# A change to a kernel

A Trainium2 kernel in raw Bass. Each change is traced through the code before it is run; then its result is given, and at the end why.

## The inputs

From the reference program:

~~~python
D_MODEL = 1024
BATCH = 1
SEQ = 512
DEPTH = 1
HEAD_DIM = 64
N_HEADS = D_MODEL // HEAD_DIM
N_HEADS_A = N_HEADS // 2
N_HEADS_B = N_HEADS - N_HEADS_A
DILATED_CONFIGS = ((128, 1), (512, 4), (2048, 16))
BLOCK = 128
KV_RANK = D_MODEL // 8
IDX_HEADS = 8
IDX_DIM = 64
IDX_SCALE = (IDX_HEADS * IDX_DIM) ** -0.5
TOPK_MAX = 256
D_FF = -(-8 * D_MODEL // (3 * 256)) * 256
EPS = 1e-6
SPLITS = (N_HEADS_A * HEAD_DIM, N_HEADS_A * HEAD_DIM, N_HEADS_A * HEAD_DIM,
          N_HEADS_B * HEAD_DIM, KV_RANK,
          IDX_HEADS * IDX_DIM, IDX_DIM, IDX_HEADS)
D_IN = sum(SPLITS)
D_MIX = 2 * D_MODEL
D_CONV = D_MIX // 2
D_LRU = D_MIX - D_CONV
CONV_GROUPS = 8
LRU_HEADS = 8
LRU_HEAD_DIM = D_LRU // LRU_HEADS
CONV_KERNEL = 31
SHORT_CONV = 4
LRU_C = 8.0
D_IN_2 = 3 * D_CONV + 2 * D_LRU
_drawn_inputs = setup_inputs
def setup_inputs(seed=0):
    out = dict(first_inputs(seed))
    for name, value in second_inputs(seed + 1).items():
        if name != "x":
            out[name + "_2"] = value
    return out
def setup_inputs(seed=0):
    import zlib
    import numpy as np
    out = dict(_drawn_inputs(seed))
    spreads = {}
    factors = {'b_ada': 3.321,
     'g_attn': 3.475,
     'kv_norm_g': 8.0,
     'g_ffn': 8.0,
     'dw_b_2': 6.475,
     'cln_g_2': 3.789,
     'cln_b_2': 8.0,
     'pw2_b_2': 7.011,
     'br_2': 46.048,
     'bi_2': 8.0}
    for name, (base, spread) in spreads.items():
        noise = np.random.default_rng([zlib.crc32(name.encode()), seed]).standard_normal(out[name].shape)
        drawn = base * np.exp(spread * noise) if base else spread * noise
        out[name] = __import__('jax').numpy.asarray(drawn.astype(out[name].dtype))
    for name, factor in factors.items():
        out[name] = (out[name] * factor).astype(out[name].dtype)
    return out
~~~

## The kernel

This version passes the check below. Parts that the changes do not touch are left out, as marked.

~~~python
from contextlib import ExitStack
import concourse.bass as bass
from concourse import mybir
F32 = mybir.dt.float32
F32R = mybir.dt.float32r
ALU = mybir.AluOpType
ACT = mybir.ActivationFunctionType
P = 128
T = 512
TT = T // P
D = 1024
KD = D // P
D_FF = 2816
KF = D_FF // P
HD = 64
# ... lines 16 to 19 left out
NCOL = 256
CONV = 31
SHORT = 4
# ... lines 23 to 29 stand in the diff
C_DOWN = C_GU + 2 * (D_FF // NCOL)
C_IN2 = C_DOWN + 12
C_LRU = C_IN2 + 20
C_PW2 = C_LRU + 4
C_OUT2 = C_PW2 + 4
C_END = C_OUT2 + 4
# ... lines 36 to 42 left out
ADA_PE = list(range(0, ADA_FIRST, 2))
# ... lines 44 to 50 stand in the diff
TAPS_A, TAPS_B = (10, 10, 10, 10), (10, 10, 10, 18)
VECS = [("b_ada", 48), ("mod_b_2", 24), ("g_attn", 8), ("g_ffn", 8), ("g_final", 8), ("norm_g_2", 8),
        ("final_g_2", 8), ("cln_g_2", 8), ("cln_b_2", 8), ("pw2_b_2", 8), ("sc_b_2", 8), ("dw_b_2", 8),
        ("br_2", 8), ("bi_2", 8), ("lam_2", 8), ("sc_w_2", 32), ("pad", 48), ("dw_w_2", 248)]
VROW = {}
_at = 0
for _name, _n in VECS:
    VROW[_name] = _at
    _at += _n
NVEC_DMAS = len(VECS) - 1 + 1
def build(nc, a, out):
    with ExitStack() as ctx:
        offset = [nc.sbuf_base + (-nc.sbuf_base) % 64]
        def fixed(name, shape, dt=F32, at=None):
            n = 4
            for s in shape[1:]:
                n *= s
            if at is None:
                at = offset[0]
                offset[0] += (n + 63) // 64 * 64
                assert offset[0] <= nc.sbuf_usable_end, (name, offset[0])
            return nc.alloc_sbuf_tensor_at(name, shape, dt, offset=at), at
        def sem(name):
            return ctx.enter_context(nc.semaphore(name))
        xT, _ = fixed("xT", [P, KD, T])
        act_hi, at_hi = fixed("act_hi", [P, KD, T], F32R)
        act_lo, at_lo = fixed("act_lo", [P, KD, T], F32R)
        w_stage = [fixed(f"w_stage{b}", [P, KD, NCOL])[0] for b in range(2)]
        w_hi = [fixed(f"w_hi{b}", [P, KD, NCOL], F32R)[0] for b in range(2)]
        w_lo = [fixed(f"w_lo{b}", [P, KD, NCOL], F32R)[0] for b in range(2)]
        tmp = [fixed(f"tmp{b}", [P, T])[0] for b in range(4)]
        rstd, _ = fixed("rstd", [P, T])
        ident, _ = fixed("ident_sb", [P, P])
        ones, _ = fixed("ones", [P, P])
        vcol, _ = fixed("vcol", [P, 512])
        mod, _ = fixed("mod", [P, 72])
        scale1, _ = fixed("scale1", [P, 4, KD])
        c_sb, _ = fixed("c_sb", [P, 2, KD])
        c_act, _ = fixed("c_act", [P, 2, KD])
# ... lines 90 to 96 stand in the diff
        ckv_ss, _ = fixed("ckv_ss", [P, 3, TT])
        region = offset[0]
        dist, _ = fixed("dist_sb", [P, T])
        maskA, _ = fixed("maskA_sb", [P, T])
        causal, _ = fixed("causal_sb", [P, 2, P])
# ... lines 102 to 105 left out
        va, _ = fixed("va", [P, TT, T])
        qbT, _ = fixed("qbT", [P, 4, T])
        x_nat, _ = fixed("x_nat", [P, TT, D], at=at_qa)
# ... lines 109 to 111 left out
        probs = tmp[2:4] + [fixed(f"probs{b}", [P, T], at=at_score + 2048 * b)[0] for b in range(2)]
        top8 = [None] + [fixed(f"top8_{i}", [P, 8])[0] for i in range(1, TT)]
        qiT, at_qi = fixed("qiT", [P, 4, T])
# ... lines 115 to 117 left out
        ckv, at_ckv = fixed("ckv", [P, TT, P])
        ckvT, _ = fixed("ckvT", [P, T])
        wuk, _ = fixed("wuk", [P, 4, P])
# ... lines 121 to 126 left out
        kvg, _ = fixed("kvg", [P, P])
        wiT, _ = fixed("wiT", [P, T], at=at_comb[0])
        vrow, _ = fixed("vrow", [P, 4, P], at=at_wuv)
        first_end = offset[0]
        offset[0] = region
        ff_hi, _ = fixed("ff_hi", [P, KF, T], F32R)
        ff_lo, _ = fixed("ff_lo", [P, KF, T], F32R)
        ada2_stage, _ = fixed("ada2_stage", [P, KD, NCOL])
        ada2_acc, _ = fixed("ada2_acc", [P, NCOL])
# ... lines 136 to 138 left out
        conv, at_conv = fixed("conv", [P, KD, T])
        lgate, at_lgate = fixed("lgate", [P, KD, T])
        cgate, _ = fixed("cgate", [P, KD, T])
        wr, _ = fixed("wr_sb", [P, 8, P])
        wi, _ = fixed("wi2_sb", [P, 8, P])
        decay = [fixed(f"decay{m}", [P, T])[0] for m in range(2)]
        hidden = [fixed("hidden0", [P, T])[0], rstd]
        lru_hi, _ = fixed("lru_hi", [P, KD, T], F32R, at=at_lgate)
        lru_lo, _ = fixed("lru_lo", [P, KD, PADL + 1 + T], F32R, at=at_l)
        ln_hi, _ = fixed("ln_hi", [P, KD, T], F32R, at=at_v)
        ln_lo, _ = fixed("ln_lo", [P, KD, T], F32R, at=at_conv)
        o_nat, _ = fixed("o_nat", [P, TT, D], at=at_v)
        bank = [ctx.enter_context(nc.psum_tensor(f"bank{b}", [P, 512], F32)) for b in range(8)]
        def col(name, j):
            c = VROW[name] + j
            return vcol[:, c:c + 1]
        def modc(j):
            return mod[:, j:j + 1]
        SH1, SC1, GA1, SH2, SC2, GA2, SH3, SC3, GA3 = (KD * j for j in range(9))
# ... lines 158 to 166 left out
        s_lo = sem("w_lo_ready")
        s_wused = sem("w_used")
# ... lines 169 to 172 left out
        s_adaacc = sem("ada_acc_ready")
        s_adamm = sem("ada_acc_used")
        s_mod = sem("mod_ready")
        s_set = sem("dve_set")
# ... lines 177 to 179 left out
        s_xt = sem("x_turned")
# ... lines 181 to 187 stand in the diff
        s_ahi = sem("act_hi_ready")
        s_alo = sem("act_lo_ready")
        s_acc = sem("in_acc_ready")
        s_free = sem("in_acc_free")
# ... lines 192 to 210 left out
        s_pt = sem("probsT_ready")
# ... lines 212 to 218 left out
        s_racc = sem("residual_acc_ready")
        s_res = sem("residual_added")
        s_guacc = sem("gu_acc_ready")
        s_silu = sem("silu_ready")
# ... lines 223 to 228 stand in the diff
        s_v = sem("v_ready")
        s_gate = sem("gates_copied")
        s_conv = sem("conv_step")
# ... lines 232 to 243 left out
        s_scan = sem("scan_done")
        s_lhi = sem("lru_hi_ready")
        s_llo = sem("lru_lo_ready")
        s_mean = sem("mean_sum")
        s_mu = sem("mean_ready")
        s_cen = sem("centred")
        s_lnu = sem("ln_scaled")
# ... lines 251 to 431 left out
        def _(pe):
            def chunk_ready(n):
                pe.wait_ge(s_lo, n + 1)
            def normed_parts(j, k):
                pe.wait_ge(s_alo, KD * j + k + 1)
            def tile(dst, b, cols, n_k, rhs_hi, rhs_lo, first=True, last=True, wait=None):
                for k in range(n_k):
                    if wait:
                        wait(k)
                    wh, wl = w_hi[b][:, k, cols], w_lo[b][:, k, cols]
                    pe.matmul(dst, wh, rhs_hi(k), start=(first and k == 0), stop=False)
# ... lines 443 to 448 stand in the diff
                    if wait:
                        wait(k)
                    ah, al = act_hi[:, k, ts], act_lo[:, k, ts]
                    pe.matmul(dst, ah, w_hi[b][:, k, cols], start=(k == 0), stop=False)
                    pe.matmul(dst, ah, w_lo[b][:, k, cols], start=False, stop=False)
                    mm = pe.matmul(dst, al, w_hi[b][:, k, cols], start=False, stop=(k == KD - 1))
                return mm
# ... lines 456 to 462 left out
            for k in range(KD):
                if k >= 4:
                    pe.wait_ge(s_xTr, k - 3)
# ... lines 466 to 479 stand in the diff
                for m in range(2):
                    mm = pe.matmul(bank[7][:, 2 * c + m:2 * c + m + 1],
# ... lines 482 to 502 left out
            def acc_bank():
                if t_acc[0] >= 4:
                    pe.wait_ge(s_free, t_acc[0] - 3 + (t_acc[0] - 4 >= 5))
                b = bank[t_acc[0] % 4]
                t_acc[0] += 1
                return b
# ... lines 509 to 524 left out
            def ada_next(count):
                for _ in range(count):
                    ada_products(ada_at[0])
                    ada_at[0] += 1
            for n in range(N_IN):
# ... lines 530 to 547 stand in the diff
                                          ident[HD:HD + 8, HD:HD + 8])
                    mm.then_inc(s_wiT, 1)
# ... lines 550 to 567 left out
            pe.wait_ge(s_free, N_IN_TILES + 1)
# ... lines 569 to 575 stand in the diff
                    pe.wait_ge(s_qlT, h)
# ... lines 577 to 589 left out
                pe.matmul(bank[4 + s % 2][:, 0:n], lhs, rhs, start=True, stop=True).then_inc(s_s, 1)
# ... lines 591 to 600 stand in the diff
                g = s // TT
                pe.wait_ge(s_pt, s + 1)
# ... lines 603 to 657 left out
            RES = [0]
            def residual(n0, rhs_hi, rhs_lo, groups=((0, KD),)):
                r0 = RES[0]
                RES[0] += KD
                def waits(j, t):
                    pe.wait_ge(s_res, j * 4 + (r0 + t - 3))
                if r0:
                    project(n0, 2, s_racc, rhs_hi, rhs_lo, waits, groups, pairs=2)
                else:
                    n = 0
                    for t in range(KD):
                        b = (n0 + n) % 2
                        if t % 2 == 0:
                            pe.wait_ge(s_lo, n0 + n + 1)
                        if t >= 4:
                            pe.wait_ge(s_res, t - 3)
# ... lines 674 to 709 stand in the diff
                pe.wait_ge(s_lo, n + 1)
# ... lines 711 to 736 left out
            for t in range(KD):
                residual_tile(C_LRU, t, lambda k: lru_hi[:, k, :], lambda k: lru_lo[:, k, 0:T],
# ... lines 739 to 752 stand in the diff
                    b = (C_PW2 + q) % 2
                    pe.wait_ge(s_lo, j * 2 + (C_PW2 + q + 1))
                    for m in range(2):
                        pe.wait_ge(s_res, 3 * KD - 3 + 2 * q + m)
                        pe.wait_ge(s_yc, j * 4 + (2 * q + m + 1))
                        tile(bank[2 * q + m][:], b, slice(m * P, (m + 1) * P), KD,
                             lambda k: ln_hi[:, k, :], lambda k: ln_lo[:, k, :],
                             wait=(lambda k: pe.wait_ge(s_lnlo, k + 1)) if (q, m) == (0, 0) else None).then_inc((s_pacc, s_wused)[m], 1)
            for t in range(KD):
# ... lines 762 to 769 stand in the diff
# ... lines 770 to 776 left out
        def _(act):
            def hi_part(n, b, half):
                act.wait_ge(s_stage[b], half * 16 + 16)
                if not isinstance(n, int) or n >= 2:
                    act.wait_ge(s_wused, n - 1)
                nc.scalar.activation(w_hi[b][:], w_stage[b][:], ACT.Copy).then_inc(s_hi, 1)
# ... lines 783 to 785 left out
            nc.scalar.activation(vcol[:, 0:208], bank[4][:, 0:208], ACT.Copy).then_inc(s_vcol, 1)
            nc.scalar.activation(vcol[:, 256:504], bank[4][:, 256:504], ACT.Copy).then_inc(s_vcol, 1)
# ... lines 788 to 809 stand in the diff
                splits[0] += 1
# ... lines 811 to 817 stand in the diff
            act_hi_parts(SH1)
            tiles = [0]
# ... lines 820 to 826 left out
            def take(n, last, dst, src, scale=1.0):
                t = tiles[0]
                arrived(n, last)
                i = nc.scalar.activation(dst, src(bank[t % 4]), ACT.Copy, scale=scale)
                tiles[0] += 1
                return i
            whole = lambda b: b[:]
            pairs = list(enumerate(PAIRS))
            def relus():
                for _ in range(PAIRS_PER_TILE):
# ... lines 837 to 843 left out
# ... lines 844 to 854 stand in the diff
                    arrived(n, True)
                    nc.scalar.activation(kiT[0:HD, :], bank[t % 4][0:HD, :], ACT.Copy)
# ... lines 857 to 869 left out
                else:
                    for m in range(2):
# ... lines 872 to 875 left out
                        else:
                            take(n, m == 1, kaT[:, 2 * (n - 7) + m, :], whole).then_inc(s_free, 1)
# ... lines 878 to 884 stand in the diff
# ... lines 885 to 889 left out
            def turned(s):
# ... lines 891 to 893 left out
# ... lines 894 to 900 stand in the diff
# ... lines 901 to 918 left out
                if s >= 8 and s - 8 < n_items and ITEMS[s - 8][0] == "B" and ITEMS[s - 8][2] == TT - 1:
                    h = ITEMS[s - 8][1]
                    half = slice(HD * (h % 2), HD * (h % 2) + HD)
                    act.wait_ge(s_uv, h + 1)
                    nc.scalar.activation(act_hi[half, 4 + h // 2, :], bank[3][half, :], ACT.Copy).then_inc(s_mhi, 1)
            for n in range(C_OUT, C_GU):
                hi_part(n + 2, n % 2, (n + 2) // 2)
            squares(lambda k: act.wait_ge(s_res, k + 1))
            act.wait_ge(s_mod, 4)
            act_hi_parts(SH2)
            act.wait_ge(s_alo, 2 * KD)
            nc.scalar.activation(nothing[:, 4:5], eps[:, 0:1], ACT.Silu).then_inc(s_silu, 2)
            with act.Fori(0, KF // 2) as j:
# ... lines 932 to 941 left out
            nc.scalar.activation(lam_t[:, 1, :], lam_t[:, 0, :], ACT.Exp, scale=-1.0).then_inc(s_lama, 1)
            act.wait_ge(s_lama, 2)
            act.wait_ge(s_lam, 2)
            nc.scalar.activation(lam_t[:, 3, :], lam_t[:, 2, :], ACT.Ln).then_inc(s_lama, 1)
# ... lines 946 to 953 stand in the diff
            act.wait_ge(s_alo, 3 * KD)
            with act.Fori(0, KD // 2) as j:
# ... lines 956 to 1005 left out
            def next_chunk():
                n = chunk[0]
                chunk[0] += 1
                hi_part(n + 2, n % 2, (n + 2) // 2)
            for _ in range((MEAN_AFTER + 1) // 2):
                next_chunk()
            act.wait_ge(s_mean, 1)
# ... lines 1013 to 1019 stand in the diff
                act.wait_ge(s_lnu, k + 1)
                if k >= 2:
                    act.wait_ge(s_lnlo, k - 1)
                nc.scalar.activation(tmp[2 + k % 2][:], tmp[k % 2][:], ACT.Silu, bias=col("cln_b_2", k)).then_inc(s_lns, 1)
            while chunk[0] < C_END - 2:
                next_chunk()
            squares(lambda k: act.wait_ge(s_res, 3 * KD + k + 1))
            for s in range(2 * TT):
                t, half = divmod(s, 2)
                act.wait_ge(s_ot, s + 1)
                nc.scalar.activation(o_nat[:, t, half * 512:(half + 1) * 512], bank[s % 4][:], ACT.Copy).then_inc(s_on, 1)
        @block.vector
        def _(dve):
# ... lines 1033 to 1067 left out
            V.tensor_tensor(mod[:, 0:16], bank[7][:, 0:16], vcol[:, 0:16], ALU.add).then_inc(s_mod, 1)
            dve.wait_ge(s_mod, 1)
# ... lines 1070 to 1082 stand in the diff
                    if k < KD:
                        if k >= 2:
                            dve.wait_ge(s_alo, KD * j + k - 1)
                        V.scalar_tensor_tensor(tmp[k % 2][:], xT[:, k, :], scale1[:, slot, k:k + 1], rstd[:],
                                               ALU.mult, ALU.mult).then_inc(s_u, 1)
                    if k >= 1:
# ... lines 1089 to 1096 stand in the diff
                    if not pairs:
# ... lines 1098 to 1108 left out
            for n in range(6):
                for _ in range(ADA_WINDOW.get(n, 0)):
# ... lines 1111 to 1117 stand in the diff
                if n == 2:
# ... lines 1119 to 1152 left out
            dve.wait_ge(s_adamm, ADA_DVE)
# ... lines 1154 to 1160 stand in the diff
                n = P * (i + 1)
# ... lines 1162 to 1184 left out
            for s in range(n_items + 9):
# ... lines 1186 to 1192 left out
                if s >= 8 and s - 8 < n_items and ITEMS[s - 8][0] == "B" and ITEMS[s - 8][2] == TT - 1:
                    h = ITEMS[s - 8][1]
# ... lines 1195 to 1214 stand in the diff
            with dve.Fori(0, KF // 2) as j:
# ... lines 1216 to 1241 left out
            V.tensor_scalar(scale1[:, 3, :], mod[:, GA3:GA3 + KD], 1.0, None, ALU.add).then_inc(s_mod, 1)
# ... lines 1243 to 1276 stand in the diff
            taps_done = [0]
# ... lines 1278 to 1313 left out
            for p in range(KD // 2):
# ... lines 1315 to 1326 left out
                for k in ks:
                    dve.wait_ge(s_mt, k + 1)
                    dve.wait_ge(s_gx, k + 1)
                    V.tensor_tensor(tmp[2 + k % 2][:], tmp[2 + k % 2][:], l_pad[:, k, 0:T], ALU.mult).then_inc(s_bx, 1)
                for k in ks:
# ... lines 1332 to 1352 stand in the diff
                    dve.wait_ge(s_lnhi, k)
                    V.tensor_tensor(ln_lo[:, k - 1, :], tmp[2 + (k - 1) % 2][:], ln_hi[:, k - 1, :].bitcast(F32), ALU.subtract).then_inc(s_lnlo, 1)
# ... lines 1355 to 1360 left out
            for k in range(KD):
# ... lines 1362 to 1364 left out
                V.scalar_tensor_tensor(tmp[k % 2][:], bank[k % 4][:], col("pw2_b_2", k), cgate[:, k, :], ALU.add, ALU.mult).then_inc(s_yc, 1)
                dve.wait_ge(s_yc, 4 + k + 1)
# ... lines 1367 to 1378 stand in the diff
TOP_STEPS = 3 + (TOPK // 8) * 6 + 6
# ... lines 1380 to 1406 left out
        elif name not in ("c", "c_2", "kv_norm_g"):
# ... lines 1408 to 1418 left out
~~~

## The check

Each version is built for the chip and then run in the instruction-level simulator with its race detector on. The run must end, and the outputs must be finite and agree with the reference within bounds. A version can fail by a data race, a semaphore race, a deadlock, NaN or inf, wrong values, a read of memory that it has not written, or a refusal by the build. The simulator fills memory that was never written with NaN and refuses most reads of bytes that still belong to an earlier tile.

## Change 1, to the kernel above

~~~diff
--- before.py
+++ after.py
@@ -23,7 +23,7 @@
 PADV, PADL = CONV - 1, SHORT - 1
 QSCALE = -(HD ** -0.5)
 IDX_SCALE = (8 * 64) ** -0.5
-W_IN_COLS = [2048, 2304, 2560, 1536, 1792, 0, 256, 512, 768, 1024, 1280]
+W_IN_COLS = [2304, 2048, 2560, 1536, 1792, 0, 256, 512, 768, 1024, 1280]
 N_IN = len(W_IN_COLS)
 C_OUT = N_IN
 C_GU = C_OUT + 4
@@ -44,7 +44,7 @@
 ADA_ORD = {c: n for n, c in enumerate(c for c in range(ADA1 + ADA2) if c not in ADA_PE)}
 ADA_DVE = ADA_ORD[ADA_LOOP]
 LRU_SLOT = 10
-MEAN_AFTER, VAR_AFTER = 1, 3
+MEAN_AFTER, VAR_AFTER, SPREAD_AFTER = 1, 3, 4
 LN_CHUNKS = (3,)
 RES_AT = (3, 5, 7)
 TAPS_V, TAPS_LX, TAPS_BEFORE = 31, 16, 26
@@ -90,7 +90,8 @@
         eps, _ = fixed("eps", [P, 1])
         lam_t, _ = fixed("lam_t", [P, 8, KD])
         wi_sb, _ = fixed("wi_sb", [P, TT, 8])
-        negmax, _ = fixed("negmax", [P, 64])
+        negmax, at_negmax = fixed("negmax", [P, 64])
+        cols, _ = fixed("norm_columns", [P, 8, TT], at=at_negmax)
         expsum, _ = fixed("expsum", [P, 64])
         expinv, at_expinv = fixed("expinv", [P, 64])
         nothing, _ = fixed("nothing", [P, 8], at=at_expinv)
@@ -181,7 +182,16 @@
         s_xTr = sem("xT_ready")
         s_sq = sem("squares_ready")
         s_sqused = sem("squares_used")
-        s_ss = sem("sum_of_squares")
+        s_gsq = sem("gained_squares_ready")
+        s_gsqused = sem("gained_squares_added")
+        s_col = sem("column_sums_ready")
+        s_mq = sem("second_mean_square_ready")
+        s_diag = sem("diagonal_ready")
+        s_diag1 = sem("second_diagonal_ready")
+        s_spread = sem("rstd_spread")
+        s_spread1 = sem("second_rstd_spread")
+        s_colstep = sem("column_step")
+        s_csum = sem("conv_added_up")
         s_sd = sem("deviation_ready")
         s_rstd = sem("rstd_ready")
         s_u = sem("scaled_ready")
@@ -223,6 +233,7 @@
         s_up = sem("up_ready")
         s_ffhi = sem("ff_hi_ready")
         s_fflo = sem("ff_lo_ready")
+        s_x1 = sem("first_block_done")
         s_xf = sem("x_normed")
         s_i2acc = sem("in2_acc_ready")
         s_sig = sem("sigmoid_ready")
@@ -443,6 +454,16 @@
                     pe.matmul(dst, wh, rhs_lo(k), start=False, stop=False)
                     mm = pe.matmul(dst, wl, rhs_hi(k), start=False, stop=(last and k == n_k - 1))
                 return mm
+            def abreast(tiles, j):
+                for k in range(KD):
+                    normed_parts(j, k)
+                    for dst, b, cols, ready in tiles:
+                        wh, wl = w_hi[b][:, k, cols], w_lo[b][:, k, cols]
+                        pe.matmul(dst, wh, act_hi[:, k, :], start=(k == 0), stop=False)
+                        pe.matmul(dst, wh, act_lo[:, k, :], start=False, stop=False)
+                        mm = pe.matmul(dst, wl, act_hi[:, k, :], start=False, stop=(k == KD - 1))
+                        if k == KD - 1:
+                            mm.then_inc(ready, 1)
             def tile_tokens(dst, b, cols, t, wait=None):
                 ts = slice(t * P, (t + 1) * P)
                 for k in range(KD):
@@ -466,14 +487,28 @@
                 for t in range(TT):
                     mm = pe.transpose(bank[k % 4][:, t * P:(t + 1) * P], x_nat[:, t, k * P:(k + 1) * P], ident[:])
                 mm.then_inc(s_xt, 1)
-            norms = [0]
-            def sum_squares(total=s_ss):
-                j = norms[0]
-                norms[0] += 1
+            def sum_squares():
                 for k in range(KD):
-                    pe.wait_ge(s_sq, KD * j + k + 1)
+                    pe.wait_ge(s_sq, k + 1)
                     mm = pe.matmul(bank[4][:], ones[:], tmp[k % 2][:], start=(k == 0), stop=(k == KD - 1))
                     mm.then_inc(s_sqused, 1)
+            norms = [0]
+            def column_sums(more=None):
+                norms[0] += 1
+                pe.wait_ge(s_sqused, KD + (KD - 1) * norms[0])
+                if more is not None:
+                    pe.wait_ge(s_gsqused, KD - 1)
+                for g, src in enumerate((rstd, more) if more is not None else (rstd,)):
+                    for t in range(TT):
+                        mm = pe.matmul(bank[4][:, g * TT + t:g * TT + t + 1], src[:, t * P:(t + 1) * P], ones[:, 0:1],
+                                       start=True, stop=True)
+                mm.then_inc(s_col, 1)
+            def spread(more=None):
+                pe.wait_ge(s_diag, TT * norms[0])
+                mm = pe.matmul(bank[4][:], ones[:], rstd[:], start=True, stop=True).then_inc(s_spread, 1)
+                if more is not None:
+                    pe.wait_ge(s_diag1, TT)
+                    pe.matmul(bank[5][:], ones[:], more[:], start=True, stop=True).then_inc(s_spread1, 1)
             def ada_products(c):
                 o = ADA_ORD[c]
                 pe.wait_ge(s_adaacc, o + 1)
@@ -530,18 +565,22 @@
                 chunk_ready(n)
                 b = n % 2
                 if n == 0:
+                    chunk_ready(1)
+                    dst = [acc_bank()[:] for _ in range(3)]
+                    abreast([(dst[0], 0, slice(0, P), s_acc), (dst[1], 0, slice(P, 2 * P), s_wused),
+                             (dst[2], 1, slice(P, 2 * P), s_acc)], 0)
+                    ada_next(1)
+                elif n == 1:
                     dst = acc_bank()
                     for t in range(TT):
-                        mm = tile_tokens(dst[:, t * P:(t + 1) * P], b, slice(0, P), t, (lambda k: normed_parts(0, k)) if t == 0 else None)
-                    mm.then_inc(s_acc, 1)
-                    ada_next(1)
-                    tile(acc_bank()[:], b, slice(P, 2 * P), KD, hi, lo).then_inc(s_wused, 1)
+                        mm = tile_tokens(dst[:, t * P:(t + 1) * P], b, slice(0, P), t)
+                    mm.then_inc(s_wused, 1)
                     ada_next(2)
                 elif n == 2:
                     tile(acc_bank()[:], b, slice(0, P), KD, hi, lo).then_inc(s_acc, 1)
-                    ada_next(1)
+                    ada_next(3)
                     tile(acc_bank()[:], b, slice(P, 2 * P), KD, hi, lo).then_inc(s_wused, 1)
-                    ada_next(2)
+                    ada_next(3)
                     pe.wait_ge(s_free, 7)
                     for t in range(TT):
                         mm = pe.transpose(bank[5][:, t * 8:(t + 1) * 8], wiT[HD:HD + 8, t * P:(t + 1) * P],
@@ -569,7 +608,7 @@
             pe.wait_ge(s_ckvT, 1)
             pe.wait_ge(s_late, 32)
             n_items = len(ITEMS)
-            O_BANK = (7, 1)
+            O_BANK, T_BANK = (7, 1), (6, 0)
             def q_lat(h):
                 half = slice(HD * (h % 2), HD * (h % 2) + HD)
                 if h >= 1:
@@ -591,10 +630,10 @@
             def turn(s):
                 i = ITEMS[s][2]
                 pe.wait_ge(s_norm, s + 1)
-                if s >= 1:
-                    pe.wait_ge(s_pt, s)
+                if s >= 2:
+                    pe.wait_ge(s_pt, s - 1)
                 for kb in range(i + 1):
-                    mm = pe.transpose(bank[6][:, kb * P:(kb + 1) * P], probs[s % 4][:, kb * P:(kb + 1) * P], ident[:])
+                    mm = pe.transpose(bank[T_BANK[s % 2]][:, kb * P:(kb + 1) * P], probs[s % 4][:, kb * P:(kb + 1) * P], ident[:])
                 mm.then_inc(s_t, 1)
             def weigh(s):
                 kind, h, i = ITEMS[s]
@@ -674,36 +713,47 @@
                         tile(bank[t % 4][:], b, slice((t % 2) * P, (t % 2 + 1) * P), KD, rhs_hi, rhs_lo).then_inc((s_racc, s_wused)[t % 2], 1)
                         n += t % 2
             residual(C_OUT, hi, lo)
-            sum_squares()
+            column_sums()
+            spread()
             pe.wait_ge(s_res, KD)
-            with pe.Fori(0, KF // 2) as j:
+            def gu_modulations(j):
+                pe.wait_ge(s_adaacc, j + (ADA_DVE + 1))
+                for m in range(2):
+                    mm = pe.matmul(bank[5][:, bass.ds(j * 2 + m, 1)], ada2_acc[:, m * P:(m + 1) * P], ones[:, 0:1],
+                                   start=True, stop=True)
+                mm.then_inc(s_adamm, 1)
+            b0, b1 = C_GU % 2, (C_GU + 1) % 2
+            low, high = slice(0, P), slice(P, 2 * P)
+            pe.wait_ge(s_lo, C_GU + 2)
+            abreast([(bank[0][:], b0, low, s_guacc), (bank[1][:], b0, high, s_wused), (bank[2][:], b1, low, s_guacc)], 1)
+            tile(bank[3][:], b1, high, KD, hi, lo).then_inc(s_wused, 1)
+            gu_modulations(0)
+            with pe.Fori(1, KF // 2) as j:
                 for q in range(2):
                     b = (C_GU + q) % 2
                     pe.wait_ge(s_lo, j * 2 + (C_GU + q + 1))
                     for m in range(2):
                         pe.wait_ge((s_silu, s_up)[q], j * 2 + (1 + m))
-                        tile(bank[2 * q + m][:], b, slice(m * P, (m + 1) * P), KD, hi, lo,
-                             wait=(lambda k: normed_parts(1, k)) if (q, m) == (0, 0) else None).then_inc((s_guacc, s_wused)[m], 1)
-                pe.wait_ge(s_adaacc, j + (ADA_DVE + 1))
-                for m in range(2):
-                    mm = pe.matmul(bank[5][:, bass.ds(j * 2 + m, 1)], ada2_acc[:, m * P:(m + 1) * P], ones[:, 0:1],
-                                   start=True, stop=True)
-                mm.then_inc(s_adamm, 1)
+                        tile(bank[2 * q + m][:], b, slice(m * P, (m + 1) * P), KD, hi, lo).then_inc((s_guacc, s_wused)[m], 1)
+                gu_modulations(j)
             pe.wait_ge(s_silu, 2 + KF)
             pe.wait_ge(s_up, 2 + KF)
             pe.wait_ge(s_fflo, 2 + KF)
             residual(C_DOWN, lambda k: ff_hi[:, k, :], lambda k: ff_lo[:, k, :], ((0, 8), (8, 8), (16, 6)))
-            sum_squares()
-            sum_squares()
+            column_sums(tmp[2])
+            spread(tmp[2])
             pe.wait_ge(s_res, 2 * KD)
-            with pe.Fori(0, KD // 2) as j:
+            b0, b1 = C_IN2 % 2, (C_IN2 + 1) % 2
+            pe.wait_ge(s_lo, C_IN2 + 2)
+            abreast([(bank[0][:], b0, low, s_i2acc), (bank[1][:], b0, high, s_wused), (bank[2][:], b1, low, s_i2acc)], 2)
+            tile(bank[3][:], b1, high, KD, hi, lo).then_inc(s_wused, 1)
+            with pe.Fori(1, KD // 2) as j:
                 for q in range(2):
                     b = (C_IN2 + q) % 2
                     pe.wait_ge(s_lo, j * 2 + (C_IN2 + q + 1))
                     for m in range(2):
                         pe.wait_ge((s_sig, s_v)[q], j * 2 + (1 + m))
-                        tile(bank[2 * q + m][:], b, slice(m * P, (m + 1) * P), KD, hi, lo,
-                             wait=(lambda k: normed_parts(2, k)) if (q, m) == (0, 0) else None).then_inc((s_i2acc, s_wused)[m], 1)
+                        tile(bank[2 * q + m][:], b, slice(m * P, (m + 1) * P), KD, hi, lo).then_inc((s_i2acc, s_wused)[m], 1)
             pe.wait_ge(s_lruw, 32)
             for slot in range(KD, C_LRU - C_IN2):
                 n = C_IN2 + slot
@@ -739,14 +789,14 @@
                               lambda t: pe.wait_ge(*((s_gate, 3 * KD - 3 + t) if t < 4 else (s_res, 2 * KD + t - 3))),
                               lru_ready)
                 if t == MEAN_AFTER:
-                    pe.wait_ge(s_conv, CONV * KD)
+                    pe.wait_ge(s_csum, KD - 1)
                     pe.wait_ge(s_r, KD)
                     pe.wait_ge(s_i, KD)
-                    for k in range(KD):
-                        mm = pe.matmul(bank[5][:], ones[:], conv[:, k, :], start=(k == 0), stop=(k == KD - 1))
-                    mm.then_inc(s_mean, 1)
+                    pe.matmul(bank[5][:], ones[:], tmp[3][:], start=True, stop=True).then_inc(s_mean, 1)
                 if t == VAR_AFTER:
-                    sum_squares()
+                    column_sums()
+                if t == SPREAD_AFTER:
+                    spread()
             pe.wait_ge(s_res, 3 * KD - 4)
             with pe.Fori(0, 2) as j:
                 for q in range(2):
@@ -762,8 +812,9 @@
                 residual_tile(C_OUT2, t, hi, lo,
                               lambda t: pe.wait_ge(*((s_yc, 4 + 4 + t + 1) if t < 4 else (s_res, 3 * KD + t - 3))),
                               lambda k: pe.wait_ge(s_yclo, k + 1))
-            sum_squares()
-            pe.wait_ge(s_xf, 2 * KD)
+            column_sums()
+            spread()
+            pe.wait_ge(s_xf, KD)
             pe.wait_ge(s_res, 4 * KD)
             for s in range(2 * TT):
                 t, half = divmod(s, 2)
@@ -788,22 +839,35 @@
             for k in range(KD):
                 act.wait_ge(s_xt, k + 1)
                 nc.scalar.activation(xT[:, k, :], bank[k % 4][:], ACT.Copy).then_inc(s_xTr, 1)
+            def first_squares():
+                for k in range(KD):
+                    act.wait_ge(s_xTr, k + 1)
+                    if k >= 2:
+                        act.wait_ge(s_sqused, k - 1)
+                    nc.scalar.activation(tmp[k % 2][:], xT[:, k, :], ACT.Square).then_inc(s_sq, 1)
+                act.wait_ge(s_sqused, KD)
+                nc.scalar.activation(rstd[:], bank[4][:], ACT.Sqrt, bias=eps[:, 0:1], scale=1.0 / D).then_inc(s_sd, 1)
             norms = [0]
-            def squares(ready, src=None, chunks=0, next_chunk=None):
+            def squares(ready, src=None, gains=None, between=None):
+                norms[0] += 1
                 j = norms[0]
-                norms[0] += 1
+                nc.scalar.activation(nothing[:, 4:5], eps[:, 0:1], ACT.Sqrt)
                 for k in range(KD):
                     ready(k)
-                    if KD * j + k >= 2:
-                        act.wait_ge(s_sqused, KD * j + k - 1)
-                    nc.scalar.activation(tmp[k % 2][:], (src or xT)[:, k, :], ACT.Square).then_inc(s_sq, 1)
-                for _ in range(chunks):
-                    next_chunk()
-                act.wait_ge(s_sqused, KD * (j + 1))
-                if j >= 1:
-                    act.wait_ge(s_rstd, j)
-                act.wait_ge(s_set, 2)
-                nc.scalar.activation(rstd[:], bank[4][:], ACT.Sqrt, bias=eps[:, 0:1], scale=1.0 / D).then_inc(s_sd, 1)
+                    if k >= 3:
+                        act.wait_ge(s_sqused, KD + (KD - 1) * (j - 1) + k - 2)
+                    nc.scalar.activation((tmp[k % 2] if k else rstd)[:], (src or xT)[:, k, :], ACT.Square).then_inc(s_sq, 1)
+                    if gains:
+                        if k >= 2:
+                            act.wait_ge(s_gsqused, k - 1)
+                        nc.scalar.activation(tmp[3 if k else 2][:], xT[:, k, :], ACT.Square, scale=col(gains, k)).then_inc(s_gsq, 1)
+                if between:
+                    between()
+                act.wait_ge(s_col, j)
+                nc.scalar.activation(cols[:, 0, :], bank[4][:, 0:TT], ACT.Sqrt, bias=eps[:, 0:1], scale=1.0 / D).then_inc(s_sd, 1)
+                if gains:
+                    act.wait_ge(s_mq, 1)
+                    nc.scalar.activation(cols[:, 4, :], cols[:, 3, :], ACT.Sqrt, bias=eps[:, 0:1], scale=1.0 / D).then_inc(s_sd, 1)
             splits = [0]
             def act_hi_parts(shift):
                 j = splits[0]
@@ -811,7 +875,8 @@
                 for k in range(KD):
                     act.wait_ge(s_u, KD * j + k + 1)
                     nc.scalar.activation(act_hi[:, k, :], tmp[k % 2][:], ACT.Identity, bias=modc(shift + k)).then_inc(s_ahi, 1)
-            squares(lambda k: act.wait_ge(s_xTr, k + 1))
+            act.wait_ge(s_set, 2)
+            first_squares()
             hi_part(0, 0, 0)
             hi_part(1, 1, 0)
             act.wait_ge(s_mod, 2)
@@ -844,11 +909,11 @@
                     nc.scalar.activation(relu[s % 2][:, 0:n], bank[4 + s % 2][:, 0:n], ACT.Relu).then_inc(s_relu, 1)
             for n in range(N_IN):
                 if n == 0:
-                    take(n, False, ckv[:].rearrange("p t r -> p (t r)"), whole).then_inc(s_free, 1)
-                    take(n, True, qiT[:, 0, :], whole).then_inc(s_free, 1)
-                elif n == 1:
                     take(n, False, qiT[:, 1, :], whole).then_inc(s_free, 1)
                     take(n, True, qiT[:, 2, :], whole).then_inc(s_free, 1)
+                elif n == 1:
+                    take(n, False, qiT[:, 0, :], whole).then_inc(s_free, 1)
+                    take(n, True, ckv[:].rearrange("p t r -> p (t r)"), whole).then_inc(s_free, 1)
                 elif n == 2:
                     take(n, False, qiT[:, 3, :], whole).then_inc(s_free, 1)
                     t = tiles[0]
@@ -878,7 +943,7 @@
                         relus()
                 hi_part(n + 2, n % 2, (n + 2) // 2)
             assert tiles[0] == N_IN_TILES
-            O_BANK = (7, 1)
+            O_BANK, T_BANK = (7, 1), (6, 0)
             n_items = len(ITEMS)
             def exponentials(s):
                 n = P * (ITEMS[s][2] + 1)
@@ -894,7 +959,7 @@
                 if s >= 3:
                     act.wait_ge(s_pv, s - 2)
                 nc.scalar.activation(probsT[s % 3][:, 0:i + 1, :].rearrange("p k q -> p (k q)"),
-                                     bank[6][:, 0:n], ACT.Copy).then_inc(s_pt, 1)
+                                     bank[T_BANK[s % 2]][:, 0:n], ACT.Copy).then_inc(s_pt, 1)
             for s in range(n_items + 9):
                 if s < n_items:
                     if s + 2 < n_items and ITEMS[s + 2][0] == "B" and ITEMS[s + 2][2] == 0:
@@ -946,8 +1011,7 @@
             with act.Fori(0, 6) as j:
                 for q in range(2):
                     hi_part(j * 2 + (C_DOWN + q + 2), (C_DOWN + q) % 2, j + (C_DOWN + q + 2) // 2)
-            squares(lambda k: act.wait_ge(s_res, KD + k + 1))
-            squares(lambda k: act.wait_ge(s_xf, k + 1))
+            squares(lambda k: act.wait_ge(s_res, KD + k + 1), gains="g_final")
             act.wait_ge(s_mod, 7)
             act_hi_parts(SH3)
             nc.scalar.activation(nothing[:, 4:5], eps[:, 0:1], ACT.Sigmoid).then_inc(s_sig, 2)
@@ -1013,7 +1077,10 @@
             nc.scalar.activation(tmp[2][:], bank[5][:], ACT.Copy, scale=1.0 / D).then_inc(s_mu, 1)
             act.wait_ge(s_gx, KD)
             act.wait_ge(s_llo, KD)
-            squares(lambda k: act.wait_ge(s_cen, k + 1), conv, (VAR_AFTER + 1) // 2 - (MEAN_AFTER + 1) // 2, next_chunk)
+            def chunks_to_var():
+                while chunk[0] < C_LRU + (VAR_AFTER + 1) // 2:
+                    next_chunk()
+            squares(lambda k: act.wait_ge(s_cen, k + 1), conv, between=chunks_to_var)
             for k in range(KD):
                 if k in LN_CHUNKS:
                     next_chunk()
@@ -1070,13 +1137,46 @@
             fold("g_attn", SC1, 0)
             dve.wait_ge(s_mod, 2)
             norms = [0]
-            def rstd_ready():
+            def add_squares(k, gained=False):
+                j = norms[0] + 1
+                if k == 0:
+                    return
+                dve.wait_ge(s_sq, KD * j + k + 1)
+                dve.wait_ge(s_sqused, KD + (KD - 1) * (j - 1) + k - 1)
+                V.tensor_tensor(rstd[:], rstd[:], tmp[k % 2][:], ALU.add).then_inc(s_sqused, 1)
+                if gained:
+                    dve.wait_ge(s_gsq, k + 1)
+                    if k >= 2:
+                        dve.wait_ge(s_gsqused, k - 1)
+                    V.tensor_tensor(tmp[2][:], tmp[2][:], tmp[3][:], ALU.add).then_inc(s_gsqused, 1)
+            sds, links = [1], [0]
+            def link(i):
+                links[0] += 1
+                i.then_inc(s_colstep, 1)
+                dve.wait_ge(s_colstep, links[0])
+            def diagonal(dst, c, ready):
+                for t in range(TT):
+                    V.tensor_scalar(dst[:, t * P:(t + 1) * P], ident[:], cols[:, c, t:t + 1], None, ALU.mult).then_inc(ready, 1)
+            def rstd_columns():
                 norms[0] += 1
-                dve.wait_ge(s_sd, norms[0])
-                V.reciprocal(rstd[:], rstd[:]).then_inc(s_rstd, 1)
-                dve.wait_ge(s_rstd, norms[0])
+                sds[0] += 1
+                dve.wait_ge(s_sd, sds[0])
+                link(V.reciprocal(cols[:, 1, :], cols[:, 0, :]))
+                diagonal(rstd, 1, s_diag)
+            def rstd_columns_2():
+                norms[0] += 1
+                dve.wait_ge(s_sd, sds[0] + 1)
+                link(V.reciprocal(cols[:, 1, :], cols[:, 0, :]))
+                link(V.tensor_tensor(cols[:, 2, :], cols[:, 1, :], cols[:, 1, :], ALU.mult))
+                V.tensor_tensor(cols[:, 3, :], cols[:, 2, :], bank[4][:, TT:2 * TT], ALU.mult).then_inc(s_mq, 1)
+                diagonal(tmp[2], 1, s_diag1)
+                sds[0] += 2
+                dve.wait_ge(s_sd, sds[0])
+                link(V.reciprocal(cols[:, 5, :], cols[:, 4, :]))
+                link(V.tensor_tensor(cols[:, 6, :], cols[:, 5, :], cols[:, 1, :], ALU.mult))
+                diagonal(rstd, 6, s_diag)
             splits = [0]
-            def normed(slot, shift):
+            def normed(slot, shift, rstd):
                 j = splits[0]
                 splits[0] += 1
                 for k in range(KD + 1):
@@ -1089,8 +1189,10 @@
                         dve.wait_ge(s_ahi, KD * j + k)
                         V.scalar_tensor_tensor(act_lo[:, k - 1, :], tmp[(k - 1) % 2][:], modc(shift + k - 1),
                                                act_hi[:, k - 1, :].bitcast(F32), ALU.add, ALU.subtract).then_inc(s_alo, 1)
-            rstd_ready()
-            normed(0, SH1)
+            dve.wait_ge(s_sd, 1)
+            V.reciprocal(rstd[:], rstd[:]).then_inc(s_rstd, 1)
+            dve.wait_ge(s_rstd, 1)
+            normed(0, SH1, rstd)
             pairs = list(enumerate(PAIRS))
             def scores_sum(count):
                 for _ in range(count):
@@ -1111,7 +1213,7 @@
                     ada(c)
                     c += 1
                 if n == 1:
-                    dve.wait_ge(s_free, 1)
+                    dve.wait_ge(s_free, 4)
                     for t in range(TT):
                         V.tensor_tensor_reduce(tmp[2][:, t * P:(t + 1) * P], ckv[:, t, :], ckv[:, t, :], 1.0, 0.0,
                                                ALU.mult, ALU.add, ckv_ss[:, 0, t:t + 1]).then_inc(s_ckv, 1)
@@ -1154,7 +1256,7 @@
             V.tensor_tensor(mod[:, 16:2 * ADA_LOOP], bank[7][:, 16:2 * ADA_LOOP], vcol[:, 16:2 * ADA_LOOP], ALU.add).then_inc(s_mod, 1)
             dve.wait_ge(s_mod, 3)
             fold("g_ffn", SC2, 1)
-            O_BANK = (7, 1)
+            O_BANK, T_BANK = (7, 1), (6, 0)
             n_items = len(ITEMS)
             def least(s):
                 kind, h, i = ITEMS[s]
@@ -1195,20 +1297,24 @@
                     low(NH + h, bank[3], 4 + h // 2)
             dve.wait_ge(s_mod, 4)
             added = [0]
-            def residual(n0, gain, groups=1):
+            def residual(n0, gain, groups=1, gained=False):
                 r0 = added[0]
                 added[0] += KD
-                for k in range(KD):
-                    dve.wait_ge(*((s_wused, n0 + groups * (k // 2 + 1)) if k % 2 else (s_racc, (r0 + k) // 2 + 1)))
-                    V.scalar_tensor_tensor(xT[:, k, :], bank[k % 4][:], gain(k), xT[:, k, :], ALU.mult, ALU.add).then_inc(s_res, 1)
+                for k in range(KD + 1):
+                    if k < KD:
+                        dve.wait_ge(*((s_wused, n0 + groups * (k // 2 + 1)) if k % 2 else (s_racc, (r0 + k) // 2 + 1)))
+                        V.scalar_tensor_tensor(xT[:, k, :], bank[k % 4][:], gain(k), xT[:, k, :], ALU.mult, ALU.add).then_inc(s_res, 1)
+                    if k >= 1:
+                        add_squares(k - 1, gained)
             def residual_2(n0, r0, t):
                 dve.wait_ge(*((s_wused, n0 + t // 2 + 1) if t % 2 else (s_racc, (r0 + t) // 2 + 1)))
                 V.scalar_tensor_tensor(xT[:, t, :], bank[t % 4][:], scale1[:, 3, t:t + 1], xT[:, t, :],
                                        ALU.mult, ALU.add).then_inc(s_res, 1)
             residual(C_OUT, lambda k: modc(GA1 + k))
-            rstd_ready()
+            rstd_columns()
             dve.wait_ge(s_res, KD)
-            normed(1, SH2)
+            dve.wait_ge(s_spread, 1)
+            normed(1, SH2, bank[4])
             ada_steps = steps[0]
             dve.memset(nothing[:, 1:2], 0.0).then_inc(s_up, 2)
             dve.memset(nothing[:, 3:4], 0.0).then_inc(s_fflo, 2)
@@ -1243,34 +1349,37 @@
             lam = vcol[:, VROW["lam_2"]:VROW["lam_2"] + KD]
             L = lambda r: lam_t[:, r, :]
             ls = [0]
-            def link(i):
+            def lam_link(i):
                 ls[0] += 1
                 i.then_inc(s_lam, 1)
                 dve.wait_ge(s_lam, ls[0])
             dve.wait_ge(s_lama, 2)
-            link(V.tensor_scalar(L(2), L(1), 1.0, None, ALU.add))
-            link(V.tensor_scalar(L(0), L(2), -1.0, 1e-37, ALU.add, ALU.max))
+            lam_link(V.tensor_scalar(L(2), L(1), 1.0, None, ALU.add))
+            lam_link(V.tensor_scalar(L(0), L(2), -1.0, 1e-37, ALU.add, ALU.max))
             dve.wait_ge(s_lama, 3)
-            link(V.reciprocal(L(6), L(0)))
-            link(V.tensor_tensor(L(6), L(6), L(1), ALU.mult))
-            link(V.tensor_tensor(L(6), L(6), L(3), ALU.mult))
-            link(V.tensor_scalar(L(5), L(0), 1e-30, None, ALU.is_lt))
-            link(V.tensor_tensor(L(5), L(5), L(1), ALU.mult))
-            link(V.tensor_tensor(L(6), L(6), L(5), ALU.add))
-            link(V.tensor_scalar(L(7), lam, -1.0, 0.0, ALU.mult, ALU.max))
-            link(V.tensor_tensor(L(6), L(6), L(7), ALU.add))
-            link(V.tensor_scalar(L(5), L(6), 8.0, None, ALU.mult))
-            link(V.tensor_scalar(L(4), L(6), -8.0, None, ALU.mult))
+            lam_link(V.reciprocal(L(6), L(0)))
+            lam_link(V.tensor_tensor(L(6), L(6), L(1), ALU.mult))
+            lam_link(V.tensor_tensor(L(6), L(6), L(3), ALU.mult))
+            lam_link(V.tensor_scalar(L(5), L(0), 1e-30, None, ALU.is_lt))
+            lam_link(V.tensor_tensor(L(5), L(5), L(1), ALU.mult))
+            lam_link(V.tensor_tensor(L(6), L(6), L(5), ALU.add))
+            lam_link(V.tensor_scalar(L(7), lam, -1.0, 0.0, ALU.mult, ALU.max))
+            lam_link(V.tensor_tensor(L(6), L(6), L(7), ALU.add))
+            lam_link(V.tensor_scalar(L(5), L(6), 8.0, None, ALU.mult))
+            lam_link(V.tensor_scalar(L(4), L(6), -8.0, None, ALU.mult))
             assert ls[0] == LAM_STEPS
             dve.wait_ge(s_mod, 7)
-            residual(C_DOWN, lambda k: modc(GA2 + k), 3)
-            rstd_ready()
+            V.tensor_tensor(scale1[:, 0, :], scale1[:, 2, :], vcol[:, VROW["g_final"]:VROW["g_final"] + KD], ALU.mult).then_inc(s_mod, 1)
+            residual(C_DOWN, lambda k: modc(GA2 + k), 3, gained=True)
+            rstd_columns_2()
             dve.wait_ge(s_res, 2 * KD)
+            dve.wait_ge(s_mod, 8)
+            dve.wait_ge(s_spread, 2)
+            normed(0, SH3, bank[4])
+            dve.wait_ge(s_spread1, 1)
+            dve.wait_ge(s_u, 3 * KD)
             for k in range(KD):
-                V.scalar_tensor_tensor(xT[:, k, :], xT[:, k, :], col("g_final", k), rstd[:], ALU.mult, ALU.mult).then_inc(s_xf, 1)
-            dve.wait_ge(s_xf, KD)
-            rstd_ready()
-            normed(2, SH3)
+                V.scalar_tensor_tensor(xT[:, k, :], xT[:, k, :], col("g_final", k), bank[5][:], ALU.mult, ALU.mult).then_inc(s_x1, 1)
             V.memset(v_pad[:, :, 0:PADV], 0.0).then_inc(s_v, 1)
             V.memset(l_pad[:, :, 0:PADL], 0.0).then_inc(s_v, 1)
             taps = [(k, tap) for p in range(KD // 2) for tap in range(CONV) for k in (2 * p, 2 * p + 1)]
@@ -1332,21 +1441,32 @@
                     dve.wait_ge(s_bx, k + 1)
                     V.tensor_tensor_scan(hidden[k % 2][:], decay[k % 2][:], tmp[2 + k % 2][:], 0.0, ALU.mult, ALU.add).then_inc(s_scan, 1)
             convolve(len(taps))
+            dve.wait_ge(s_scan, KD)
+            dve.wait_ge(s_conv, CONV * KD)
+            for k in range(1, KD):
+                if k >= 2:
+                    dve.wait_ge(s_csum, k - 1)
+                V.tensor_tensor(tmp[3][:], (conv[:, 0, :] if k == 1 else tmp[3][:]), conv[:, k, :], ALU.add).then_inc(s_csum, 1)
+            dve.wait_ge(s_x1, KD)
             for t in range(MEAN_AFTER + 1):
                 residual_2(C_LRU, 2 * KD, t)
             dve.wait_ge(s_mu, 1)
             for k in range(KD):
                 V.tensor_tensor(conv[:, k, :], conv[:, k, :], tmp[2][:], ALU.subtract).then_inc(s_cen, 1)
+                if k >= 1:
+                    add_squares(k - 1)
+            add_squares(KD - 1)
             for t in range(MEAN_AFTER + 1, VAR_AFTER + 1):
                 residual_2(C_LRU, 2 * KD, t)
             dve.wait_ge(s_cen, KD)
-            rstd_ready()
+            rstd_columns()
+            dve.wait_ge(s_spread, 3)
             t = VAR_AFTER + 1
             for k in range(KD + 1):
                 if k < KD:
                     if k >= 2:
                         dve.wait_ge(s_lns, k - 1)
-                    V.scalar_tensor_tensor(tmp[k % 2][:], conv[:, k, :], col("cln_g_2", k), rstd[:], ALU.mult, ALU.mult).then_inc(s_lnu, 1)
+                    V.scalar_tensor_tensor(tmp[k % 2][:], conv[:, k, :], col("cln_g_2", k), bank[4][:], ALU.mult, ALU.mult).then_inc(s_lnu, 1)
                 if k >= 1:
                     dve.wait_ge(s_lns, k)
                     V.tensor_copy(ln_hi[:, k - 1, :], tmp[2 + (k - 1) % 2][:]).then_inc(s_lnhi, 1)
@@ -1367,12 +1487,16 @@
                 V.tensor_copy(act_hi[:, k, :], tmp[k % 2][:]).then_inc(s_ychi, 1)
                 dve.wait_ge(s_ychi, k + 1)
                 V.tensor_tensor(act_lo[:, k, :], tmp[k % 2][:], act_hi[:, k, :].bitcast(F32), ALU.subtract).then_inc(s_yclo, 1)
-            for t in range(KD):
-                residual_2(C_OUT2, 3 * KD, t)
-            rstd_ready()
+            for t in range(KD + 1):
+                if t < KD:
+                    residual_2(C_OUT2, 3 * KD, t)
+                if t >= 1:
+                    add_squares(t - 1)
+            rstd_columns()
             dve.wait_ge(s_res, 4 * KD)
+            dve.wait_ge(s_spread, 4)
             for k in range(KD):
-                V.scalar_tensor_tensor(xT[:, k, :], xT[:, k, :], col("final_g_2", k), rstd[:], ALU.mult, ALU.mult).then_inc(s_xf, 1)
+                V.scalar_tensor_tensor(xT[:, k, :], xT[:, k, :], col("final_g_2", k), bank[4][:], ALU.mult, ALU.mult).then_inc(s_xf, 1)
 VROWS = (128, 80, 128, 120)
 NCONST = 4
 CKV_STEPS = 2 * TT + 1
~~~

### Trace

1. Hunks in order.
- `W_IN_COLS`: first two entries swapped. `SPREAD_AFTER = 4` added.
- `cols` [P,8,TT] placed over `negmax`.
- Semaphores: `s_ss` removed; `s_gsq`, `s_gsqused`, `s_col`, `s_mq`, `s_diag`, `s_diag1`, `s_spread`, `s_spread1`, `s_colstep`, `s_csum`, `s_x1` added.
- PE: `abreast` (three tiles per k); `sum_squares` for the first norm only; `column_sums` and `spread` on banks 4 and 5; input chunks 0 to 2 rearranged; `T_BANK = (6, 0)`; first trips of the two gated loops peeled; mean from `tmp[3]`; final wait on `s_xf` lowered to KD.
- ACT: `first_squares`; new `squares` with rstd as first target; takes of n 0 and 1 exchanged; probsT from two banks; gained squares.
- DVE: `add_squares`, `rstd_columns`, `rstd_columns_2`; `normed` takes its factor from PSUM; `residual` interleaves `add_squares`; convolution sums; last loop interleaved.

2. Do the swapped input columns still reach the right buffers? Chunk 0 now holds columns 2304 to 2559, and both halves go to `qiT[:, 1, :]` and `qiT[:, 2, :]`. Chunk 1 holds 2048 to 2303: its upper half is tile 2 of `abreast`, taken into `qiT[:, 0, :]`; its lower half is tile 3, taken into `ckv`. Banks 0, 1, 2, 3 match `bank[t % 4]`. The DVE wait `dve.wait_ge(s_free, 4)` follows ckv to fourth place. The mapping agrees.

3. Is chunk 0 marked used too early in `abreast`? At k = 7 tiles 0, 1, 2 are issued in turn and the middle one carries `s_wused`. The Trainium skill states for TensorE that matmuls start and complete in program order, so tile 0's reads of w_hi[0] and w_lo[0] are over by then. Each tile has its own PSUM bank and its own start at k = 0, so one group's first matmul does not clear another's bits. Chunk 1 is marked by `mm.then_inc(s_wused, 1)` after its token tiles. `s_wused` is still one per chunk.

4. Do the two turn banks collide? `turn(s)` waits `s_pt` at s-1 for s >= 2. Turn 2 waits for 1, the evacuation of item 0 from bank 6; turn 3 waits for 2, item 1 from bank 0. Bank 0's input tiles were drained before `pe.wait_ge(s_free, N_IN_TILES + 1)` passes. That ordering holds in the printed lines.

5. First norm: `act.wait_ge(s_set, 2)` now stands before `first_squares`, so eps is set. Eight `s_sq` and eight `s_sqused` follow, `s_sd` reaches 1, and DVE takes the reciprocal. After it `s_sq` is 8, `s_sqused` is 8.

6. The second norm, DVE side, in `residual(C_OUT, ...)`. Each trip adds bank k into xT, then runs `add_squares(k - 1, gained)`. norms[0] is 0, so j = 1.
- k = 0: waits `s_racc` 1, raises `s_res` to 1.
- k = 1: waits `s_wused` C_OUT + 1, raises `s_res` to 2; `add_squares(0)` returns at `if k == 0`.
- k = 2: waits `s_racc` 2, raises `s_res` to 3; `add_squares(1)` does `dve.wait_ge(s_sq, KD * j + k + 1)`, which is 8 + 1 + 1 = 10.
- k = 3, which would raise `s_res` to 4, stands behind that wait on the same queue.

7. Who raises `s_sq` to 10? ACT's second call, `squares(lambda k: act.wait_ge(s_res, k + 1))`, at its k = 1. Its own waits are `s_res` 1 and 2, already met. The question is whether ACT gets there. The lines just before it are
`for n in range(C_OUT, C_GU):` / `hi_part(n + 2, n % 2, (n + 2) // 2)`.
With C_OUT = 11 and C_GU = 15, n runs 11, 12, 13, 14, and the chunks prepared are 13, 14, 15, 16. `hi_part` waits `act.wait_ge(s_wused, n - 1)`: 12, 13, 14, 15. The last wants all four output-projection chunks used.

8. Who raises `s_wused` to 15? PE in `residual(C_OUT, hi, lo)`, where r0 is 0. Odd t carry `s_wused`: t = 1 gives 12, t = 3 gives 13, t = 5 gives 14, t = 7 gives 15. DVE's own wait `n0 + groups * (k // 2 + 1)` gives 15 for k = 7, which confirms the numbering. Before each tile from t = 4 PE runs `pe.wait_ge(s_res, t - 3)`:
- t = 4 wants 1, t = 5 wants 2, t = 6 wants 3: all met after DVE's k = 2.
- t = 7 wants 4, which only DVE's k = 3 supplies.

9. The circle: DVE at k = 2 waits for `s_sq` 10 from ACT; ACT at `hi_part(16)` waits for `s_wused` 15 from PE; PE at t = 7 waits for `s_res` 4 from DVE's k = 3. Could another increment break it? `s_sq` is raised only in `first_squares` (8 in all) and in `squares`, after the blocked `hi_part`. The four-bank rotation cannot let t = 7 go earlier. In the version before, DVE's residual loop held no wait on ACT's squares, so it ran all eight adds and the circle did not exist. No ordering of ready work avoids it, because each queue is in order.

10. Correction sought: might ACT start squares before the last weight chunk? The `for` loop is plain Python and `squares` follows it directly, so the instructions are emitted in that order on ACT.

11. Remaining places briefly. For C_DOWN the same form recurs: the six-trip Fori prepares chunks through C_DOWN + 13, whose `s_wused` wait needs the whole projection, while DVE holds at `add_squares(1, True)`. For the last norm ACT's chunks stop at C_END - 1, waiting only for C_END - 2, which t = 3 of the output gives; DVE's k = 0 to 2 do not hinder that, so it closes.

12. `cols` over `negmax`: ACT's first write to it follows `act.wait_ge(s_col, j)`, long after the attention items; `nothing[:, 4:5]`, over expinv, is written after `hi_part(16)`, which itself depends on the output projection. Neither race is met before the stop.

13. Forecast: the second norm is expected to stop with DVE, ACT and PE waiting on each other, on every schedule; nothing printed before it fails. Deadlock ranks first.

Verdict before the run: it deadlocks (chance of passing: 3 in 100).

### Result

The version deadlocked.

~~~text
DeadlockException: Deadlock detected!
simulate(): machine quiescent with 47 timeline(s) still parked — deadlock:
  core 0 I-2677: parked on SemWait { wait: SyncWait { sync_type: semaphore, id: 173, ant_name: Some("residual_added"), wait_mode: sem_ge_imm, wait_value: Some(4), wait_reg: None }, receive_overhead_ns: 29 }
  core 0 I-2694: parked on D
~~~

## Trying a fix

Steps 6 to 9 found this fault. The message's `residual_added` wait for 4 is PE's t = 7 in `residual(C_OUT, hi, lo)`; the text is cut at the next entry. `add_squares(1)` must follow DVE's k = 3 addition; step 11's C_DOWN case shares that loop and is mended with it.

~~~diff
--- before.py
+++ after.py
@@ -1301,10 +1301,10 @@
                 r0 = added[0]
                 added[0] += KD
-                for k in range(KD + 1):
+                for k in range(KD + 2):
                     if k < KD:
                         dve.wait_ge(*((s_wused, n0 + groups * (k // 2 + 1)) if k % 2 else (s_racc, (r0 + k) // 2 + 1)))
                         V.scalar_tensor_tensor(xT[:, k, :], bank[k % 4][:], gain(k), xT[:, k, :], ALU.mult, ALU.add).then_inc(s_res, 1)
-                    if k >= 1:
-                        add_squares(k - 1, gained)
+                    if k >= 2:
+                        add_squares(k - 2, gained)
             def residual_2(n0, r0, t):
                 dve.wait_ge(*((s_wused, n0 + t // 2 + 1) if t % 2 else (s_racc, (r0 + t) // 2 + 1)))
~~~

DVE now raises `s_res` to 4 (12 for C_DOWN) before its first wait on `s_sq`. PE can then run all its tiles, ACT prepares its last chunk and reaches `squares`. The seven additions per norm and every semaphore total stay the same, and tile k - 2 is still added before ACT's square k + 0 overwrites its buffer. ACT's order is kept, so its writes over `expinv` stay late. The risk is a second fault in the long, so far unreached part: reused banks, `tmp` or the gained squares. Chance of passing: 64 in 100.

The patched version passed the check.

The run confirms that both residual norms now end; the patched version was not run on a chip. It cures the circle by adding each square one trip later. "`add_squares(1)` must follow DVE's k = 3 addition" is too strong: moving `hi_part(16)` behind ACT's square 1 would also open it. "tile k - 2 is still added" holds from k = 3, since tile 0 sits in `rstd`. The C_DOWN half rests on `project`'s left-out body.

## Why change 1 failed

The waits in the code decide the case: a queue may wait inside a loop for a second engine only if nothing that engine must finish first needs a later trip of the loop. Before the change DVE's `residual` loop held no wait on ACT's squares, so ACT could finish its chunks first. The Trainium skill gives ACT and DVE strict FIFO queues and names unsatisfiable waits as a cause of hangs, so a chip would hang too (not run).

The trace in hindsight. The forecast was right, and steps 6 to 9 decided it; their values recount. The result settles step 10's doubt about ACT's order. Step 11's second circle, at C_DOWN, was never reached in the failing version. It recounts: DVE would hold with `s_res` at 11 while the printed wait, `j * 4 + (r0 + t - 3)`, asks 12 for the last tile, though `project`'s body is left out. The patched version raises 12 before DVE's first wait there. It leaves the last norm's loop as it was, and its pass bears out step 11's finding that this one closes.

To carry over. When work on one queue is interleaved so that it waits for a second engine inside a loop, list everything the second engine must finish before its first signal, and check that none of it needs, directly or through another engine, anything that the waiting queue does only after that wait, such as a later trip of the loop.
